# A change to a kernel

A Trainium2 kernel in raw Bass. Each change is traced through the code before it is run; then its result is given, and at the end why.

## The inputs

From the reference program:

~~~python
D_MODEL = 2048
BATCH = 1
SEQ = 256
DEPTH = 2
N_A_LAYERS = DEPTH // 2
N_B_LAYERS = DEPTH - N_A_LAYERS
SSM_WIDTH = D_MODEL // 2
SSM_GROUP = 16
SSM_GROUPS = SSM_WIDTH // SSM_GROUP
SSM_STATE = 64
DT_MIN = 0.001
DT_MAX = 0.1
N_HEADS = 16
HEAD_DIM = 128
N_KV_HEADS = 4
HEADS_PER_KV = N_HEADS // N_KV_HEADS
ATTN_WIDTH = N_HEADS * HEAD_DIM
KV_WIDTH = N_KV_HEADS * HEAD_DIM
N_BRANCH = 3
CMP_BLOCK = 32
CMP_STRIDE = 16
SEL_BLOCK = 64
N_SELECT = 16
WINDOW = 512
Q_BLOCK = 64
B_IN_WIDTH = ATTN_WIDTH * (1 + N_BRANCH) + N_BRANCH * N_HEADS
LN_EPS = 1e-5
DEEPNORM_ALPHA = (2 * DEPTH) ** 0.25
DEEPNORM_BETA = (8 * DEPTH) ** -0.25
MASK_VALUE = -1e30
FORCE_SCORE = 1e6
N_RET_HEADS = D_MODEL // (2 * HEAD_DIM)
N_NA_HEADS = D_MODEL // (2 * HEAD_DIM)
N_DIFF_HEADS = D_MODEL // (2 * HEAD_DIM)
N_X_HEADS = 4
X_HEAD_DIM = 128
N_MEM = 256
GRID_W = 64
NA_WIN_ROWS = 8
NA_WIN_COLS = 16
RET_CHUNK = 128
ATTN_BLOCK = 128
FFN_HIDDEN = -((-8 * D_MODEL) // (3 * 256)) * 256
def setup_inputs(seed=0):
    out = dict(first_inputs(seed))
    for name, value in second_inputs(seed + 1).items():
        if name != "x":
            out[name + "_2"] = value
    return out
def setup_inputs(seed=0):
    import zlib
    import numpy as np
    out = dict(_drawn_inputs(seed))
    spreads = {}
    factors = {'a_lam_re': 64.0,
     'a_lam_im': 48.056,
     'a_log_dt': 50.376,
     'a_b_re': 64.0,
     'a_b_im': 64.0,
     'a_c_re': 64.0,
     'a_c_im': 64.0,
     'a_b_glu': 8.0,
     'cmp_pos_k': 8.0,
     'cmp_pos_v': 8.0,
     'norm_xattn_g_2': 8.0,
     'norm_mem_g_2': 8.0,
     'norm_ffn_g_2': 2.766,
     'ret_out_g_2': 5.851,
     'na_q_g_2': 8.0,
     'na_k_g_2': 8.0,
     'na_rpb_2': 3.428,
     'diff_q_g_2': 7.781,
     'diff_k_g_2': 5.177,
     'lambda_k2_2': 3.317,
     'diff_out_g_2': 5.717,
     'xq_g_2': 8.0,
     'xk_g_2': 8.0}
    for name, (base, spread) in spreads.items():
        noise = np.random.default_rng([zlib.crc32(name.encode()), seed]).standard_normal(out[name].shape)
        drawn = base * np.exp(spread * noise) if base else spread * noise
        out[name] = jnp.asarray(drawn.astype(out[name].dtype))
    for name, factor in factors.items():
        out[name] = (out[name] * factor).astype(out[name].dtype)
    return out
~~~

## The kernel

This version passes the check below. Parts that the changes do not touch are left out, as marked.

~~~python
import math
from itertools import chain as join
from contextlib import ExitStack
import numpy as np
import concourse.bass as bass
from concourse import mybir
F32 = mybir.dt.float32
F32R = mybir.dt.float32r
ALU = mybir.AluOpType
ACT = mybir.ActivationFunctionType
AX_X = mybir.AxisListType.X
P = 128
D = 2048
T = 256
MT = T // P
FT = D // P
SLOTS = 4
SPLIT_SLOTS = 2
# ... lines 19 to 36 left out
XH = 4
# ... lines 38 to 40 left out
DEPTH = 2
# ... lines 42 to 67 left out
class Dense:
    def __init__(self, plan, src, kt, cols, blocks, chunks, style, iters=1, hidden=False, joined=False, order=None):
        self.src, self.kt, self.cols, self.blocks, self.style = src, kt, cols, blocks, style
# ... lines 71 to 82 left out
    def block(self, c, b):
        return self.block0 + c * self.blocks + b
    def blocks_before(self, i, c, b):
        return i * (self.body * self.blocks) + self.block(c, b)
# ... lines 87 to 94 left out
def program(nc, a, out):
    ctx = ExitStack()
    with ctx:
        def sb(name, *shape, dt=F32):
            return ctx.enter_context(nc.sbuf_tensor(name, list(shape), dt))
        def ps(name, *shape):
            return ctx.enter_context(nc.psum_tensor(name, list(shape), F32))
        def sem(name):
            return ctx.enter_context(nc.semaphore(name))
# ... lines 104 to 109 left out
        with ExitStack() as over:
            hidH = over.enter_context(nc.sbuf_tensor("hidH", [P, FFN_PARTS[0], T], F32R))
# ... lines 112 to 114 left out
        with ExitStack() as over:
            over.enter_context(nc.sbuf_tensor("below_gates", [P, 10752], F32))
            gateH = over.enter_context(nc.sbuf_tensor("gateH", [P, FT, NGATE], F32R))
            gateL = over.enter_context(nc.sbuf_tensor("gateL", [P, FT, NGATE], F32R))
        with ExitStack() as over:
            over.enter_context(nc.sbuf_tensor("below_lows", [P, 8192], F32))
            outL = over.enter_context(nc.sbuf_tensor("outL", [P, FT, T], F32R))
        with ExitStack() as over:
            over.enter_context(nc.sbuf_tensor("below_gelu", [P, 10752], F32))
            geluL = over.enter_context(nc.sbuf_tensor("geluL", [P, 8, T], F32R))
        with ExitStack() as over:
            over.enter_context(nc.sbuf_tensor("below_heads", [P, 10752], F32))
            headL = over.enter_context(nc.sbuf_tensor("headL", [P, NH, T], F32R))
        xoH, xoL = hidH[:, 8:8 + XH, :], hidH[:, 12:12 + XH, :]
# ... lines 129 to 132 left out
        probT = sb("probT", P, 2, 512)
# ... lines 134 to 136 left out
        earlier = sb("earlier", P, MT, T)
# ... lines 138 to 176 left out
        psA = ps("psA", P, 2, 512)
        psB = ps("psB", P, 512)
        psC = ps("psC", P, 512)
# ... lines 180 to 219 left out
        xqT = area(0, XH, T)
# ... lines 221 to 226 left out
        landed = [sem(f"weights_landed_{s}") for s in range(SLOTS)]
# ... lines 228 to 247 left out
        turned = sem("tiles_turned")
# ... lines 249 to 257 left out
        probs_ready, probs_turned, probT_ready, o_ready, o_used = (
            sem("probs_ready"), sem("probs_turned"), sem("probT_ready"), sem("o_ready"), sem("o_used"))
        branch_summed = sem("branch_summed")
        cross_highs = sem("cross_attention_highs_made")
# ... lines 262 to 286 left out
        def columns(w, kt, cols):
            v = w.rearrange("(t p) n -> p t n", p=P)
            return lambda j, k=0: v[:, k * kt:(k + 1) * kt, bass.ts(j, cols)]
# ... lines 290 to 303 left out
        kv_mem = [(feat(a["w_xkv_2"][l], 0, XH, joined=False), tok(a["w_xkv_2"][l], 1, 1, 4)) for l in range(DEPTH)]
# ... lines 305 to 330 left out
        def tail(l):
            xq = feat(a["w_xq_2"][l], 0, XH)
            xo = tok(a["w_xo_2"][l], 0, 4, 1)
# ... lines 334 to 342 left out
            return xq, xo, parts
# ... lines 344 to 348 left out
        def attn(q, k, K, v, mode, bias=None, gate=None, halves=1, **more):
            return dict(q=q, k=k, K=K, v=v, mode=mode, bias=bias, gate=gate, halves=halves,
# ... lines 351 to 371 left out
                    part.append(u)
                nsa[hh].append(part)
        nsa_units = [u for half in nsa for part in half for u in part]
        na = [attn(nqT[:, h, :], nkT[:, h, :], T, lambda t, o, h=h: nv[:, t, h * DH:(h + 1) * DH], "bias",
                   table[:, h, :].rearrange("p (q k) -> p q k", q=MT), fin="copy", to=nqT[:, h, :], q_head=h)
# ... lines 377 to 383 stand in the diff
                    held=c == 0, joins=c == 1, halves=2, fin="copy", to=dqT[:, 2 * h:2 * h + 2, :],
                    values_after=(c_v, h // 2))
               for h in range(H8) for c in range(2)]
        groups = units = 0
        for part in (*nsa[0], *nsa[1], na, xat[0], dif, xat[1]):
            for u in part:
                u["n"], u["group"] = units, groups
# ... lines 391 to 394 left out
        def q_pairs(v, n, means=(psA[:, 0, :], psA[:, 1, :])):
            return [dict(x=v[:, k:k + 2, :], wide=False, rows=True, factor=q_factor[:, MT * k:MT * (k + 2)],
                         means=means) for k in range(0, n, 2)]
        norm_mem = [u for l in range(DEPTH) for u in pairs(mem_kT[:, l], XH, C_XK + l)]
        norm_ret = pairs(rqT, H8, C_RET)
        norm_na = q_pairs(nqT, H8) + pairs(nkT, H8, C_NAK)
        norm_x = [q_pairs(xqT, XH, [acc[:, 2 * layers[l][0].pair(0) + 1, :]] * 2) for l in range(DEPTH)]
# ... lines 402 to 407 left out
        norm_do = [dict(x=dqT[:, 2 * h:2 * h + 2, :], h=h, wide=True, rows=False, group=dif[2 * h + 1]["group"],
                        squares=area(13312 + 512 * (h % 2), 2 * T),
                        means=dif_banks[0][:, 2 * h:2 * h + 2] if h < EARLY else
                        psC[:, 2 * (h - EARLY):2 * (h - EARLY) + 2],
                        spread=dif_banks[h % 2][:, T:2 * T], roots=dif_roots[:, 2 * h:2 * h + 2]) for h in range(H8)]
        DIF_STEPS = [1] * 12 + [2, 2, 1, 1, 1, 1, 1]
        def mean_bank(u):
            return u["means"][u["n"] % 2] if u["rows"] else psA[:, u["n"] % 2, :]
# ... lines 416 to 426 left out
        scaled_later = {id(ph) for l in range(DEPTH) for ph in
                        (layers[l][0], *(x for pair in layers[l][2] for x in pair))} | {id(ph) for ph in (ab_rk, ab_rv, ab_nq, ab_nk, ab_nv, ab_rg, c_q, c_k, c_v)}
        cross_units = {id(layers[l][1]): xat[l] for l in range(DEPTH)}
        inputs_at = {id(s5_glu): (geluH, geluL), id(b_out): (hidH, headL), id(ab_out): (hidH, outL), id(c_out): (hidL, outL)}
        for _, xo_, parts_ in layers:
            inputs_at[id(xo_)] = (xoH, xoL)
# ... lines 433 to 459 left out
        def take_left(act, ph, i, c, dst):
            act.wait_ge(blocks_done, ph.blocks_before(i, c, ph.blocks))
            first = 2 * ph.pair(c)
            act.copy(dst, acc[:, first:first + 2, 0:T]).then_inc(left_out, 1)
# ... lines 464 to 469 left out
        def drain_chunk(eng, ph, i, c, fn):
            eng.wait_ge(blocks_done, ph.blocks_before(i, c, ph.blocks))
# ... lines 472 to 518 left out
        block = ctx.enter_context(nc.Block())
        @block.sync
        def _(sp):
            sp.dma_start(ldt2[64:96, :], a["a_log_dt"][0].rearrange("(j h) -> j h", h=2)).then_inc(ldt_landed, 16)
            def fetch(src, ph, slot, number, first):
                if first >= SLOTS:
                    sp.wait_ge(l_made, number * 2 - 2 * (SLOTS - 1))
                if first - SLOTS in W1_BLOCKS:
                    sp.wait_ge(blocks_done, first - SLOTS + 1)
                dst = ring[:, slot, :]
                if ph is not None:
                    dst = dst.rearrange("p (t n) -> p t n", t=ph)
                sp.dma_start(dst, src).then_inc(landed[slot], 16)
            def stream(ph):
                for i in range(ph.iters):
                    for c in range(ph.body):
                        for b in range(ph.blocks):
                            n = ph.block(c, b)
                            fetch(ph.src(i, c, b), ph.kt, n % SLOTS, ph.blocks_before(i, c, b), n)
            def stream_w1(ph, w):
                for b in range(2):
                    n = ph.block0 + b
                    fetch(w.rearrange("(j p) n -> p j n", p=P)[:, b * 16:(b + 1) * 16, :], 16, n % SLOTS, n, n)
            at = s5_u
            for k in range(2):
# ... lines 544 to 546 left out
                fetch(at.src(0, 0, k), at.kt, k, k, k)
            for dst, src in rows[ACT_ROWS:]:
                sp.dma_start(dst, src).then_inc(consts_landed, 16)
            for n in range(2, SLOTS):
# ... lines 551 to 567 left out
            def stream_tail(l):
                xq, xo, parts = layers[l]
# ... lines 570 to 582 left out
        def _(pool):
# ... lines 584 to 652 left out
            def phase(q):
# ... lines 654 to 665 left out
                pool.tensor_tensor(cos, cos, sin, ALU.subtract).then_inc(phase_ready, 1)
# ... lines 667 to 695 left out
            for hh in range(2):
                for r in range(1, BRANCHES):
                    for u in nsa[hh][r]:
                        pool.wait_ge(o_used, u["group"] + 1)
# ... lines 700 to 726 left out
        def _(pe):
# ... lines 728 to 730 left out
            def turn_steps(call, src, rms=None):
                for k in range(FT // 2):
# ... lines 733 to 745 left out
                    ins.then_inc(turned, 1)
                    if k % 2 == 1:
                        yield
            def turn_chunk(call, ph, i, c):
                j = i * ph.body + c
                pe.wait_ge(drained[ph.pair(c)], ph.pair_uses(i, c) + 1)
                for k in (2 * j, 2 * j + 1):
# ... lines 753 to 759 left out
                    ins.then_inc(turned, 1)
            def turn_piece(call, k):
# ... lines 762 to 770 left out
                ins.then_inc(turned, 1)
# ... lines 772 to 787 left out
            def spread_rows(rms):
                pe.wait_ge(rstd_ready, rms + 1)
                to_rows(psA[:, 0, 0:T], rstd).then_inc(row_spread, 1)
            def one_block(ph, i, c, b, turn_call=None, splits=(), hidden_before=None, late=None, tiles=None):
# ... lines 792 to 795 left out
                lows = ph.blocks_before(i, c, b) * 2
                half = ph.kt // 2
                pe.wait_ge(l_made, lows + 1)
                s = ph.block(c, b) % SPLIT_SLOTS
                high, low = (w[:, s, :].rearrange("p (t n) -> p t n", t=ph.kt) for w in (wH, wL))
                if ph.style == "tok":
                    last_k = ph.blocks * ph.kt - 1
                    if i == 0 and c == 0 and splits:
                        pe.wait_ge(act_l, split_steps(splits[0]) + b + 1)
                    if i == 0 and c == 0 and ph.hidden:
                        pe.wait_ge(hid_l, hidden_before + ph.kt // 2 * (b + 1))
                    for t in range(ph.kt) if tiles is None else tiles:
                        k = b * ph.kt + t
                        if t == half:
                            pe.wait_ge(l_made, lows + 2)
                        if c == 0 and id(ph) in cross_units:
                            pe.wait_ge(o_used, cross_units[id(ph)][t]["group"] + 1)
                        for m in range(MT):
                            rows = slice(m * P, (m + 1) * P)
                            for n, (x, w) in enumerate(((xH, high), (xH, low), (xL, high))):
                                ins = pe.matmul(pair[:, m, :], x[:, ph.order[b] * ph.kt + t, rows], w[:, t, :],
# ... lines 817 to 819 left out
                    if tiles is not None and tiles[-1] != ph.kt - 1:
                        return
                elif ph.joined:
                    bank = pair[:, b, :]
                    for t in range(ph.kt):
# ... lines 825 to 832 left out
                        ins = pe.matmul(bank[:, T:2 * T], low[:, t, :], xH[:, t, :], start=False,
                                        stop=t == ph.kt - 1)
                        if t == half - 1:
                            ins.then_inc(halves_done, 1)
                else:
                    for f in range(ph.cols // P):
                        dst = pair[:, 0, (b + f) * T:(b + f + 1) * T]
                        for t in range(ph.kt):
# ... lines 841 to 844 left out
                            for n, (x, w) in enumerate(((xH, high), (xL, high), (xH, low))):
                                ins = pe.matmul(dst, w[:, t, f * P:(f + 1) * P], x[:, t, :],
                                                start=t == 0 and n == 0,
                                                stop=t == ph.kt - 1 and n == 2)
# ... lines 849 to 851 left out
            def glu_half(c, k):
# ... lines 853 to 856 left out
                pe.wait_ge(l_made, 2 * ph.block(c, 0) + 1 + k)
                pe.wait_ge(act_l, split_steps(S_GELU) + 1 + k)
                s = ph.block(c, 0) % SPLIT_SLOTS
                high, low = (w[:, s, :].rearrange("p (t n) -> p t n", t=ph.kt) for w in (wH, wL))
                half = ph.kt // 2
                for f in range(ph.cols // P):
                    for t in range(half * k, half * (k + 1)):
                        for n, (x, w) in enumerate(((geluH, high), (geluL, high), (geluH, low))):
                            ins = pe.matmul(banks[:, f, :], w[:, t, f * P:(f + 1) * P], x[:, t, :],
                                            start=t == 0 and n == 0, stop=t == ph.kt - 1 and n == 2)
# ... lines 867 to 906 left out
                for j in range(2 * MT):
                    ins = pe.matmul(mean_bank(u)[:, j:j + 1], score[:, n % 2, j * P:(j + 1) * P], mean_of[:, 0:1],
                                    start=True, stop=True)
                ins.then_inc(mean_ready, 1)
            def cross_scores(xq, u):
# ... lines 912 to 917 stand in the diff
                ins.then_inc(scores_ready, 1)
# ... lines 919 to 935 stand in the diff
                xq, xo, _ = layers[l]
                u, means = xat[l], norm_x[l]
                blocks = block_steps(xq, TURN_XA[l], late)
                next(blocks)
                next(blocks)
                spread_rows(RMS_XA[l])
                next(blocks)
                query_means(means[0])
                cross_scores(xq, u[0])
                cross_scores(xq, u[1])
                next(blocks)
# ... lines 947 to 956 stand in the diff
                cross_turn(u[3])
                cross_out(u[2])
                cross_out(u[3])
                dense_turned(xo, TURN_FFN[l], tiles=(2, 3))
            def head_means(part):
                for t in range(len(part) + 2):
# ... lines 963 to 974 left out
                    if 0 <= t - 1 < len(part) and not part[t - 1]["rows"]:
# ... lines 976 to 980 left out
                        to_rows((psB, psC)[k % 2], head_rms[:, k % 2, :]).then_inc(spread_ready, 1)
            def attend(part):
                for t in range(len(part) + 3):
                    if t < len(part):
# ... lines 985 to 990 left out
                        for m, at, K in spans(u):
                            ins = pe.matmul(psA[:, n % 2, at:at + K], u["q"][:, m * P:(m + 1) * P],
# ... lines 993 to 995 left out
                    if 0 <= t - 1 < len(part) and not part[t - 1]["held"]:
                        u = part[t - 1]
                        n, g, K = u["n"], u["group"], u["K"]
                        pe.wait_ge(probs_ready, g + 1)
                        if g >= 1:
                            pe.wait_ge(probT_ready, g)
                        for m, at, K in spans(u):
                            for kt in range(-(-K // P)):
                                w = min(P, K - kt * P)
                                to = kt * T + (0 if "causal" in u and kt == 1 else m * P)
                                ins = pe.transpose(psB[0:w, to:to + P],
                                                   score[:, n % 2, at + kt * P:at + kt * P + w], ident[:, :])
                        ins.then_inc(probs_turned, 1)
                    if 0 <= t - 2 < len(part) and not part[t - 2]["held"]:
                        u = part[t - 2]
                        g, K = u["group"], u["K"]
                        pe.wait_ge(probT_ready, g + 1)
                        if "values_after" in u:
                            await_chunk(pe, *u["values_after"])
                        if g >= 1:
                            pe.wait_ge(o_used, g)
                        kts = -(-K // P)
                        for o in range(u["halves"]):
                            for kt in range(kts):
                                w = min(P, K - kt * P)
                                first = P if "causal" in u and kt == 1 else 0
                                ins = pe.matmul(psC[:, o * T + first:(o + 1) * T], u["v"](kt, o),
                                                probT[0:w, g % 2, kt * T:(kt + 1) * T - first],
                                                start=kt == 0 and o == 0, stop=kt == kts - 1,
                                                skip_group_check=u["halves"] == 2)
# ... lines 1026 to 1040 left out
            def s5_turn(i):
# ... lines 1042 to 1044 left out
                for z in range(4):
                    ins = pe.transpose(psB[:, z * P:(z + 1) * P], wide_bc[:, z, :], ident[:, :])
                ins.then_inc(z_turned, 1)
            def s5_inputs(q):
# ... lines 1049 to 1053 left out
                for s in range(2):
                    for k in range(2):
                        rows_ = slice(32 * (j + k), 32 * (j + k + 1))
                        ins = pe.matmul(psA[:, k, s * T:(s + 1) * T], turned_bc[i % 2][rows_, s, :],
                                        uT[rows_, i, :], start=True, stop=True)
                ins.then_inc(bu_ready, 1)
            def s5_outputs(q):
# ... lines 1061 to 1064 left out
                for part in range(4):
                    for k in range(2):
                        rows_ = slice(32 * (j + k), 32 * (j + k + 1))
                        ins = pe.matmul(psC[rows_, (i % 2) * T:(i % 2 + 1) * T], turned_bc[i % 2][:, 2 + part // 2, rows_],
# ... lines 1069 to 1084 left out
            items = join(u_blocks, block_steps(s5_z), *(join(mem_turn(l), block_steps(kv_mem[l][0], TURN_MEM[l]),
                                                   block_steps(kv_mem[l][1])) for l in range(DEPTH)))
# ... lines 1087 to 1101 left out
            for s, (ph, src) in enumerate(zip(cmp_w1, (kcT, vcT))):
# ... lines 1103 to 1105 left out
                for b in range(ph.blocks):
                    n = ph.block0 + b
                    pe.wait_ge(landed[n % SLOTS], 16 * (n // SLOTS + 1))
                    for j in range(16):
                        at = 16 * b + j
                        ins = pe.matmul(psA[:, s, 0:(KVH + 1) * NCMP], ring[:, n % SLOTS, j * P:(j + 1) * P],
# ... lines 1112 to 1119 left out
            pe.matmul(psC[:, 0:2], mean_of[:, :], lam[:, 0:2], start=True, stop=True).then_inc(lam_sum, 1)
            pe.wait_ge(gate_l, 1)
            for k in range(FT):
                pe.matmul(psB[0:NGATE, :].rearrange("p (h t) -> p h t", h=2), gateH[:, k, :], act2[:, k, :, :],
# ... lines 1124 to 1187 left out
            def tail_pe(l):
                xq, xo, parts = layers[l]
                cross_attention(l, late_chunk(TURN_XA[l], (ab_out, c_out)[l]))
                for k, (ffn_in, ffn_out) in enumerate(parts):
                    if k == 0:
                        turned_blocks(ffn_in, TURN_FFN[l], RMS_FFN[l], late_chunk(TURN_FFN[l], xo), 3)
# ... lines 1194 to 1218 left out
            def dif_norms():
# ... lines 1220 to 1228 left out
                pe.wait_ge(o_used, norm_do[7]["group"] + 1)
# ... lines 1230 to 1241 left out
        @block.scalar
        def _(act):
# ... lines 1244 to 1251 left out
            def turn_steps(call, gain=None):
                for n in range(8 * call, 8 * call + 8):
                    act.wait_ge(turned, n + 1)
                    for f in range(2):
# ... lines 1256 to 1258 left out
                        act.activation(actH[:, k, :], bank, ACT.Identity, scale=scale).then_inc(turned_h, 1)
                    if n % 2 == 1:
                        yield
            def norm_out(call, l):
                for n in range(8 * call, 8 * call + 8):
                    act.wait_ge(turned, n + 1)
                    k = 2 * (n - 8 * call)
                    for f in range(2):
                        at = 16 * l + k + f
                        act.activation(ln_out[:, n % 4, f, :], turn_bank(n)[:, f * T:(f + 1) * T], ACT.Identity,
                                       bias=colsC[:, C_LNB + at:C_LNB + at + 1],
                                       scale=colsC[:, C_LNG + at:C_LNG + at + 1]).then_inc(ln_filled, 1)
                    if n % 2 == 0:
                        act.wait_ge(ln_filled, 2 * (8 * l + n - 8 * call) + 2)
                        act.copy(actH[:, k:k + 2, :], ln_out[:, n % 4, :, :]).then_inc(ln_high, 1)
            def split_piece(which, p):
                src, _, high, _ = SPLITS[which]
                act.activation(high[:, 4 * p:4 * p + 4, :], src[:, 4 * p:4 * p + 4, :], ACT.Identity).then_inc(act_h, 1)
            def split(which, ready=None):
                src, n, high, _ = SPLITS[which]
                for k in range(0, n, 4):
                    if ready is not None:
                        act.wait_ge(ready, k // 4 + 1)
                    act.activation(high[:, k:k + 4, :], src[:, k:k + 4, :], ACT.Identity)\
                        .then_inc(act_h, 1)
            def split_weights(slot, split_slot, number, landings, first, halves=(0, 1)):
                act.wait_ge(landed[slot], landings)
                for k in halves:
                    if first >= SPLIT_SLOTS:
                        act.wait_ge((halves_done, blocks_done)[k], number - (SPLIT_SLOTS - 1))
                    cols = slice(k * HALF, (k + 1) * HALF)
                    act.copy(wH[:, split_slot, cols], ring[:, slot, cols]).then_inc(h_made, 1)
            def split_at(n, halves=(0, 1)):
                split_weights(n % SLOTS, n % SPLIT_SLOTS, n, 16 * (n // SLOTS + 1), n, halves)
            def one_block(ph, i, c, b, fn):
                n = ph.block(c, b) + 1
                if n < plan["blocks"] and n not in W1_BLOCKS:
                    split_weights(n % SLOTS, n % SPLIT_SLOTS, ph.blocks_before(i, c, b) + 1,
                                  i * (16 * ph.body * ph.blocks // SLOTS) + 16 * (n // SLOTS + 1), n)
# ... lines 1298 to 1323 left out
            def row_factors(rms):
                act.wait_ge(row_spread, DEFERRED.index(rms) + 1)
                act.copy(row_factor, psA[:, 0, 0:T]).then_inc(row_kept, 1)
# ... lines 1327 to 1337 left out
            def cross_exp(u):
                n = u["n"]
                act.wait_ge(max_ready, n + 1)
                act.wait_ge(probs_turned, u["group"] - 1)
                for m in range(MT):
                    at = slice(m * T, (m + 1) * T)
                    act.activation(score[:, n % 2, at], psA[:, n % 2, at], ACT.Exp, bias=neg_max[:, n % 2, m:m + 1],
                                   scale=q_factor[:, MT * u["q_head"] + m:MT * u["q_head"] + m + 1],
                                   accum_out=denom[:, n % 2, m:m + 1]).then_inc(exp_ready, 1)
            def cross_probT(u):
# ... lines 1348 to 1357 stand in the diff
                blocks = block_steps(xq, xqT)
                next(blocks)
                next(steps)
                root_of_mean_square(RMS_XA[l], 0)
                next(blocks)
                row_factors(RMS_XA[l])
                next(blocks)
                query_square(xq, means[0], 0, u[0]["group"])
                query_root(means[0])
                split_at(xo.block(0, 0))
                cross_exp(u[0])
                cross_exp(u[1])
                take_left(act, xq, 0, 1, feat_slot(xq, xqT, 0, 1))
                cross_probT(u[0])
# ... lines 1372 to 1387 stand in the diff
                    next(turns)
                return turns
            def turned_blocks(ph, dst, steps, rms):
                blocks = block_steps(ph, dst)
                next(blocks)
# ... lines 1393 to 1424 left out
            def attend(part):
                for t in range(len(part) + 3):
# ... lines 1427 to 1435 left out
                    if 0 <= t - 1 < len(part) and not part[t - 1]["held"]:
                        u = part[t - 1]
                        g, K = u["group"], u["K"]
# ... lines 1439 to 1443 left out
                        act.copy(probT[0:w, g % 2, 0:size], psB[0:w, 0:size]).then_inc(probT_ready, 1)
# ... lines 1445 to 1451 left out
            split_at(0)
            for _ in turns:
                pass
            def small_numbers():
                act.wait_ge(cols_turned, 1)
                second = acc[:, 2 * s5_u.pair(1), :]
                act.copy(colsA[:, :], second[:, 0:P]).then_inc(cols_copied, 1)
                act.wait_ge(cols_copied, 1)
                act.activation(ssm[:, 0, :], colsA[:, A_DT:A_DT + 32], ACT.Exp).then_inc(step_sizes, 1)
                act.copy(colsB[:, :], second[:, P:2 * P]).then_inc(cols_copied, 1)
                act.copy(colsC[:, :], second[:, 2 * P:3 * P]).then_inc(cols_copied, 1)
# ... lines 1463 to 1484 left out
                for k in range(2):
                    cols = slice(k * D // 2, (k + 1) * D // 2)
                    for m in range(MT):
                        act.activation(hs[:, m, cols], hs[:, m, cols], ACT.Identity, scale=rstd[:, m:m + 1])\
                            .then_inc(scaled[m], 1)
                    yield
            def u_steps():
                numbers = small_numbers()
                next(numbers)
                for _ in block_steps(s5_u, lambda i, c, src: act.activation(
                        uT[:, bass.ds(i * 4 + 2 * c, 2), :], src, ACT.Identity)):
# ... lines 1496 to 1507 left out
            def s5_turned(i):
                act.wait_ge(z_turned, i + 1)
                act.copy(turned_bc[i % 2], psB[:, :].rearrange("p (a b) -> p a b", a=4)).then_inc(z_copied, 1)
# ... lines 1511 to 1524 left out
            def mem_v_out(dst):
                return lambda i, c, src: act.activation(dst[:, :, :], src, ACT.Identity)
            def mem_keep(ph, dst):
                if ph.style == "feat":
                    return block_steps(ph, lambda i, c, src: act.activation(
                        dst[:, 2 * c:2 * c + 2, :], src, ACT.Identity))
                return block_steps(ph, mem_v_out(dst) if ph is not kv_mem[-1][1] else None)
            items = join(
                u_blocks, block_steps(s5_z, lambda i, c, src: act.activation(
                    zT5[:, bass.ds(i * 4 + 2 * c, 2), :], src, ACT.Silu)),
                *(join(turn_steps(TURN_MEM[l], G_MEM + 16 * l), mem_keep(kv_mem[l][0], mem_kT[:, l]),
                       mem_keep(kv_mem[l][1], mem_v[:, l])) for l in range(DEPTH)))
# ... lines 1537 to 1569 left out
            for s, ph in enumerate(cmp_w1):
                dense(kv_slc[s], ksT[:, 2 * s:2 * s + 2, :])
                act.copy(mark[:, s:s + 1], consts[:, 0:1]).then_inc(h_made, 2 * ph.blocks)
# ... lines 1573 to 1580 left out
            act.copy(gateH[:, :, :], gate_w).then_inc(gate_h, 1)
            dense(kv[0])
            act.wait_ge(lam_sum, 1)
            act.activation(lam[:, 2:4], psC[:, 0:2], ACT.Exp, scale=float(P)).then_inc(lam_exp, 1)
# ... lines 1585 to 1589 left out
            act.copy(gate_T, psB[0:NGATE, 0:T]).then_inc(gate_left, 1)
# ... lines 1591 to 1596 left out
            def silu_z(k):
                def fn(i, c, src):
                    tile = 4 * i + 2 * c
                    if k > 0:
                        hh, r = divmod(k - 1, BRANCHES)
                        if r == 0:
                            act.wait_ge(o_used, nsa[hh][0][tile + 1]["group"] + 1)
# ... lines 1604 to 1653 left out
            def gate_steps():
# ... lines 1655 to 1662 left out
                act.wait_ge(o_used, na[3]["group"] + 1)
# ... lines 1664 to 1675 left out
            act.wait_ge(o_used, na[7]["group"] + 1)
# ... lines 1677 to 1679 left out
            def tail_act(l, turns):
                xq, xo, parts = layers[l]
                turns = cross_attention(l, turns)
                pairs_done = l * FFN_T // 2
                for part, (ffn_in, ffn_out) in enumerate(parts):
                    opens = part == 0
                    def cast(i, k):
                        n = ffn_in.block(0, k) + 4 * i
                        split_weights(n % SLOTS, n % SPLIT_SLOTS, n, 16 * (n // SLOTS + 1), n)
                    def hidden_high(i):
                        act.wait_ge(drained[ffn_in.pair(1)], ffn_in.pair_uses(i, 1) + 1)
                        act.activation(hidH[:, 2 * i:2 * i + 2, :], hid_f, ACT.Identity).then_inc(hid_h, 1)
# ... lines 1692 to 1723 left out
            def dif_square(u):
                act.wait_ge(o_used, u["group"] + 1)
# ... lines 1726 to 1735 left out
            def dif_norms():
# ... lines 1737 to 1746 left out
                dif_root(EARLY, 2, psC[:, 0:4])
# ... lines 1748 to 1759 left out
        @block.vector
        def _(dve):
# ... lines 1762 to 1797 left out
            def layer_norm(call, l, turn_call):
                mean_squares(call, xtok, True)
                for k in range(D // COLS):
                    for m in range(MT):
                        x = xtok[:, m, k * COLS:(k + 1) * COLS]
                        dve.tensor_scalar(x, x, moments[:, m, 0:1], rstd[:, m:m + 1], ALU.subtract, ALU.mult)\
                            .then_inc(ln_centred, 1)
                for n in range(8 * turn_call, 8 * turn_call + 8):
# ... lines 1806 to 1813 left out
                    dve.tensor_tensor(actL[:, k:k + 2, :], full, high.bitcast(F32), ALU.subtract).then_inc(turned_l, 2)
# ... lines 1815 to 1831 left out
            def turn_steps(call, gain=None):
                for n in range(8 * call, 8 * call + 8):
                    dve.wait_ge(turned_h, 2 * n + 2 - 16 * sum(call > at for at in TURN_LN))
                    for f in range(2):
# ... lines 1836 to 1838 left out
                        dve.scalar_tensor_tensor(out=actL[:, k, :], in0=bank, scalar=scale,
                                                 in1=actH[:, k, :].bitcast(F32), op0=ALU.mult,
                                                 op1=ALU.subtract).then_inc(turned_l, 1)
                    if n % 2 == 1:
                        yield
            def split_piece(which, p):
                src, _, high, low = SPLITS[which]
                at = slice(4 * p, 4 * p + 4)
                dve.wait_ge(act_h, piece_number(which, p) + 1)
                dve.tensor_tensor(low[:, at, :], src[:, at, :], high[:, at, :].bitcast(F32), ALU.subtract)\
                    .then_inc(act_l, 1)
            def split(which):
                src, n, high, low = SPLITS[which]
                for k in range(0, n, 4):
# ... lines 1853 to 1860 stand in the diff
                                      wH[:, split_slot, cols].bitcast(F32), ALU.subtract).then_inc(l_made, 1)
            def query_reciprocal(u):
                dve.wait_ge(hroot_ready, u["n"] + 1)
                chain.add(dve.reciprocal(u["factor"], u["factor"]))
                chain.settle()
            def cross_max(u):
                n, r = u["n"], q_factor[:, MT * u["q_head"]:MT * (u["q_head"] + 1)]
                dve.wait_ge(scores_ready, n + 1)
                dve.wait_ge(exp_ready, MT * (n - 1))
                dve.tensor_reduce(neg_max[:, n % 2, :], psA[:, n % 2, :].rearrange("p (m k) -> p m k", m=MT), AX_X,
# ... lines 1871 to 1875 left out
                f, s = factor[:, n % 2, :], score[:, n % 2, :].rearrange("p (m k) -> p m k", m=MT)
                dve.wait_ge(exp_ready, MT * (n + 1))
                chain.add(dve.reciprocal(f, denom[:, n % 2, :]))
                chain.settle()
                dve.tensor_tensor(s, s, f.unsqueeze(2).to_broadcast([P, MT, T]), ALU.mult).then_inc(probs_ready, 1)
# ... lines 1881 to 1887 stand in the diff
                u, means = xat[l], norm_x[l]
                blocks = block_steps(xq, xqT, RMS_XA[l])
                next(blocks)
                next(steps)
                for _ in last_stats:
                    pass
# ... lines 1894 to 1897 left out
                cross_max(u[0])
                cross_max(u[1])
                split_weights_after(xq, 0, 1, 1)
                cross_probs(u[0])
                cross_probs(u[1])
# ... lines 1903 to 1921 stand in the diff
                    row_scale(rms)
                if b == ph.blocks - 1 and ph.joined:
                    dst = feat_slot(ph, fn, i, c)
                    ins = add_right(dve, ph, i, c, dst, dst)
                    if id(ph) in scaled_later:
# ... lines 1927 to 1954 left out
            def head_norm(part):
                for t in range(len(part) + 2):
# ... lines 1957 to 1972 left out
                    x, r = u["x"], (psB, psC)[u["s"] % 2]
# ... lines 1974 to 1978 left out
            def attend(part):
                for t in range(len(part) + 3):
# ... lines 1981 to 2008 left out
                    if t < len(part):
                        u = part[t]
                        n, K = u["n"], u["K"]
                        src = psA[:, n % 2, :].rearrange("p (m k) -> p m k", m=MT)[:, :, 0:K]
                        s = score[:, n % 2, :].rearrange("p (m k) -> p m k", m=MT)[:, :, 0:K]
                        dve.wait_ge(scores_ready, n + 1)
                        if n >= 2:
                            dve.wait_ge(probs_turned, u["group"] - (0 if u["joins"] else 1))
                        if u["held"]:
                            dve.wait_ge(probs_ready, u["group"])
                        if "causal" in u:
                            ins = dve.scalar_tensor_tensor(
                                out=score[:, n % 2, P:2 * T], in0=psA[:, n % 2, P:2 * T], scalar=SCALE,
                                in1=u["bias"].rearrange("p m k -> p (m k)")[:, P:2 * T], op0=ALU.mult, op1=ALU.add)
                        elif "q_head" in u:
                            if "alibi_head" in u:
                                dve.wait_ge(alibi_ready, u["alibi_head"] + 1)
                            for m in range(MT):
                                r = q_factor[:, MT * u["q_head"] + m:MT * u["q_head"] + m + 1]
# ... lines 2028 to 2044 left out
                    if 0 <= t - 3 < len(part) and not part[t - 3]["held"]:
                        u = part[t - 3]
                        dve.wait_ge(o_ready, u["group"] + 1)
                        if u["fin"] == "gate":
                            await_chunk(dve, *u["output_after"])
                            dst = oT[:, u["h"], :] if u["r"] == 0 else zT[:, u["h8"], :]
                            ins = dve.tensor_tensor(dst, psC[:, 0:T], zT[:, u["h8"], :], ALU.mult)
                        elif u["halves"] == 2:
                            ins = dve.tensor_copy(u["to"], psC[:, :].rearrange("p (o t) -> p o t", o=2))
                        else:
                            ins = dve.tensor_copy(u["to"], psC[:, 0:T])
                        ins.then_inc(o_used, 1)
                    yield
            def residual(ph, factor_, statistics=True, turns=None, beside=None, ahead=0):
# ... lines 2059 to 2081 left out
                if ph.blocks == 1:
                    for k, (i, c) in enumerate(chunks):
                        if k > 0:
                            split_weights_after(ph, i, c, 0)
# ... lines 2086 to 2310 left out
            dve.tensor_tensor(gateL[:, :, :], gate_w, gateH[:, :, :].bitcast(F32), ALU.subtract).then_inc(gate_l, 1)
            keep(kv[0], v_slc)
            dve.wait_ge(gate_left, 1)
            dve.tensor_tensor(gate_T, gate_T, psB[0:NGATE, T:2 * T], ALU.add).then_inc(gate_added, 1)
# ... lines 2315 to 2377 left out
            def retention():
                for t in range(H8 + 1):
# ... lines 2380 to 2388 left out
                    if t >= 1:
                        dve.wait_ge(ro_ready, t)
                        dve.tensor_copy(rqT[:, t - 1, :], psC[:, 0:T]).then_inc(ro_copied, 1)
# ... lines 2392 to 2427 left out
            dve.wait_ge(o_used, na[-1]["group"] + 1)
# ... lines 2429 to 2431 left out
            def tail_dve(l, turns, last_stats):
                xq, xo, parts = layers[l]
# ... lines 2434 to 2437 left out
                for part, (ffn_in, ffn_out) in enumerate(parts):
# ... lines 2439 to 2447 left out
                    def hidden_low(i):
                        dve.wait_ge(drained[ffn_in.pair(1)], ffn_in.pair_uses(i, 1) + 1)
                        dve.wait_ge(hid_h, i + (pairs_done + 1))
                        dve.tensor_tensor(hidL[:, 2 * i:2 * i + 2, :], hid_f, hidH[:, 2 * i:2 * i + 2, :].bitcast(F32),
                                          ALU.subtract).then_inc(hid_l, 1)
# ... lines 2453 to 2492 left out
            def dif_scale(u):
                dve.wait_ge(spread_ready, u["s"] + 1)
                dve.wait_ge(o_used, u["group"] + 1)
# ... lines 2496 to 2549 left out
~~~

## The check

Each version is built for the chip and then run in the instruction-level simulator with its race detector on. The run must end, and the outputs must be finite and agree with the reference within bounds. A version can fail by a data race, a semaphore race, a deadlock, NaN or inf, wrong values, a read of memory that it has not written, or a refusal by the build. The simulator fills memory that was never written with NaN and refuses most reads of bytes that still belong to an earlier tile. The race detector takes semaphore waits and drains, with what follows from them, as order. Queue order serves between TensorE's matmuls and transposes, except in the row-tile case below; on another engine it does not order a compute instruction's write after an earlier compute instruction's read, whatever the distance. It also counts as data races, when nothing orders them, two engines on one PSUM bank and 32-partition quadrant, reads included; two matmuls from different row tiles of one tiling mode into one bank and quadrant; and two Pool instructions in which different Q7 cores both read or both write the same 16 partitions, the cores being counted from each operand's start partition. A wait on an engine's compute instruction covers its earlier compute instructions. Most reads of SBUF or PSUM bytes last written under another tensor's name are refused, padding included.

## Change 1, to the kernel above

~~~diff
--- before.py
+++ after.py
@@ -377,7 +377,8 @@
               for h in range(H8)]
         xat = [[attn(xqT[:, h, :], mem_kT[:, l, h, :], T,
                      lambda t, o, h=h, l=l: mem_v[:, l, t, h * DH:(h + 1) * DH], "plain",
-                     q_head=h) for h in range(XH)] for l in range(DEPTH)]
+                     q_head=h, turned=(psB[:, :], psA[:, 1, :])[h % 2], o=psC[:, (h % 2) * T:(h % 2 + 1) * T])
+                for h in range(XH)] for l in range(DEPTH)]
         dif = [attn(dqT[:, 2 * h + c, :], dkT[:, 2 * h + c, :], T,
                     lambda t, o, h=h: dv[:, t, h * T + o * DH:h * T + (o + 1) * DH], "bias",
                     bias=alibi[h % 2], q_head=2 * h + c, alibi_head=h, gate=lam[:, 7:8].to_broadcast([P, MT]) if c else None,
@@ -912,6 +913,8 @@
                 n = u["n"]
                 await_chunk(pe, xq, u["q_head"] // 2)
                 pe.wait_ge(exp_ready, MT * (n - 1))
+                if u["q_head"] == 3:
+                    pe.wait_ge(probT_ready, u["group"] - 1)
                 for m in range(MT):
                     ins = pe.matmul(psA[:, n % 2, m * T:(m + 1) * T], u["q"][:, m * P:(m + 1) * P], u["k"],
                                     start=True, stop=True)
@@ -919,17 +922,18 @@
             def cross_turn(u):
                 n = u["n"]
                 pe.wait_ge(probs_ready, u["group"] + 1)
-                pe.wait_ge(probT_ready, u["group"])
+                if u["q_head"] % 2 == 0:
+                    pe.wait_ge(probT_ready, u["group"] - u["q_head"] // 2)
                 for m in range(MT):
                     for kt in range(MT):
-                        ins = pe.transpose(psB[:, kt * T + m * P:kt * T + (m + 1) * P],
+                        ins = pe.transpose(u["turned"][:, kt * T + m * P:kt * T + (m + 1) * P],
                                            score[:, n % 2, m * T + kt * P:m * T + (kt + 1) * P], ident[:, :])
                 ins.then_inc(probs_turned, 1)
             def cross_out(u):
                 pe.wait_ge(probT_ready, u["group"] + 1)
-                pe.wait_ge(o_used, u["group"])
+                pe.wait_ge(o_used, u["group"] - min(u["q_head"], 1))
                 for kt in range(MT):
-                    ins = pe.matmul(psC[:, 0:T], u["v"](kt, 0), probT[:, u["group"] % 2, kt * T:(kt + 1) * T],
+                    ins = pe.matmul(u["o"], u["v"](kt, 0), probT[:, u["group"] % 2, kt * T:(kt + 1) * T],
                                     start=kt == 0, stop=kt == MT - 1)
                 ins.then_inc(o_ready, 1)
             def cross_attention(l, late):
@@ -947,10 +951,10 @@
                 cross_turn(u[0])
                 cross_turn(u[1])
                 cross_out(u[0])
+                cross_out(u[1])
                 query_means(means[1])
                 cross_scores(xq, u[2])
                 cross_scores(xq, u[3])
-                cross_out(u[1])
                 pe.wait_ge(hroot_ready, means[1]["n"] + 1)
                 one_block(xo, 0, 0, 0, tiles=(0, 1))
                 cross_turn(u[2])
@@ -1348,10 +1352,10 @@
                 g = u["group"]
                 act.wait_ge(probs_turned, g + 1)
                 act.wait_ge(o_ready, g - 1)
-                act.copy(probT[:, g % 2, :], psB[:, :]).then_inc(probT_ready, 1)
+                act.copy(probT[:, g % 2, :], u["turned"]).then_inc(probT_ready, 1)
             def cross_high(l, u):
                 act.wait_ge(o_ready, u["group"] + 1)
-                act.activation(xoH[:, u["q_head"], :], psC[:, 0:T], ACT.Identity).then_inc(cross_highs, 1)
+                act.activation(xoH[:, u["q_head"], :], u["o"], ACT.Identity).then_inc(cross_highs, 1)
             def cross_attention(l, steps):
                 xq, xo, _ = layers[l]
                 u, means = xat[l], norm_x[l]
@@ -1372,16 +1376,16 @@
                 cross_probT(u[1])
                 query_square(xq, means[1], 1, u[1]["group"] + 1)
                 cross_high(l, u[0])
+                cross_high(l, u[1])
                 query_root(means[1])
                 cross_exp(u[2])
-                cross_high(l, u[1])
                 cross_exp(u[3])
                 split_at(xo.block(1, 0), (0,))
                 cross_probT(u[2])
-                split_at(xo.block(1, 0), (1,))
                 cross_probT(u[3])
                 cross_high(l, u[2])
                 cross_high(l, u[3])
+                split_at(xo.block(1, 0), (1,))
                 turns = turn_steps(TURN_FFN[l], G_FFN + 16 * l)
                 for c in range(1, xo.body * xo.iters):
                     one_block(xo, 0, c, 0, None)
@@ -1853,8 +1857,8 @@
                     dve.wait_ge(act_h, split_steps(which) + k // 4 + 1)
                     dve.tensor_tensor(low[:, k:k + 4, :], src[:, k:k + 4, :], high[:, k:k + 4, :].bitcast(F32),
                                       ALU.subtract).then_inc(act_l, 1)
-            def split_weights(slot, split_slot, number):
-                for k in range(2):
+            def split_weights(slot, split_slot, number, halves=(0, 1)):
+                for k in halves:
                     cols = slice(k * HALF, (k + 1) * HALF)
                     dve.wait_ge(h_made, number * 2 + (k + 1))
                     dve.tensor_tensor(wL[:, split_slot, cols], ring[:, slot, cols],
@@ -1881,7 +1885,7 @@
             def cross_low(l, u):
                 h = u["q_head"]
                 dve.wait_ge(cross_highs, XH * l + h + 1)
-                dve.tensor_tensor(xoL[:, h, :], psC[:, 0:T], xoH[:, h, :].bitcast(F32), ALU.subtract)\
+                dve.tensor_tensor(xoL[:, h, :], u["o"], xoH[:, h, :].bitcast(F32), ALU.subtract)\
                     .then_inc(o_used, 1)
             def cross_attention(l, steps, last_stats):
                 xq, xo, _ = layers[l]
@@ -1903,19 +1907,20 @@
                 dst = feat_slot(xq, xqT, 0, 1)
                 by_row_factor(dst, add_right(dve, xq, 0, 1, dst, dst)).then_inc(drained[xq.pair(1)], 1)
                 cross_low(l, u[0])
+                cross_low(l, u[1])
                 query_reciprocal(means[1])
                 cross_max(u[2])
-                cross_low(l, u[1])
                 cross_max(u[3])
                 cross_probs(u[2])
                 cross_probs(u[3])
-                split_weights_after(xo, 0, 0, 0)
+                split_weights_after(xo, 0, 0, 0, (0,))
                 cross_low(l, u[2])
                 cross_low(l, u[3])
-            def split_weights_after(ph, i, c, b):
+                split_weights_after(xo, 0, 0, 0, (1,))
+            def split_weights_after(ph, i, c, b, halves=(0, 1)):
                 n = ph.block(c, b) + 1
                 if n < plan["blocks"] and n not in W1_BLOCKS:
-                    split_weights(n % SLOTS, n % SPLIT_SLOTS, ph.blocks_before(i, c, b) + 1)
+                    split_weights(n % SLOTS, n % SPLIT_SLOTS, ph.blocks_before(i, c, b) + 1, halves)
             def one_block(ph, i, c, b, fn, then=None, rms=None):
                 split_weights_after(ph, i, c, b)
                 if rms is not None:
~~~

### Trace

1. Hunks in order.
   - `xat`: each unit gains `turned` (psB for even heads, psA bank 1 for odd) and `o` (psC columns 0:T or T:2T).
   - PE `cross_scores`: head 3 also waits `probT_ready` >= group-1.
   - PE `cross_turn`: the `probT_ready` wait stays only for even heads, at group - q_head//2, and the target is `u["turned"]`.
   - PE `cross_out`: waits `o_used` >= group - min(q_head,1) and writes `u["o"]`.
   - PE order: `cross_out(u[1])` moves to directly after `cross_out(u[0])`.
   - Act `cross_probT` and `cross_high` read the new operands. `cross_high(u[1])` moves ahead of `query_root`, and weight half 1 moves after `cross_high(u[3])`.
   - DVE `split_weights` gains `halves`. `cross_low` reads `u["o"]`, `cross_low(u[1])` moves up, and half 1 is split last.

2. Numbering. Let g0 be the group of `u[0]`; g1 = g0+1, g2 = g0+2, g3 = g0+3. Counting eight-head halves over three branches as 48 units, `na` adds 8, so `xat[0]` has units 56..59. `dif` has 16 units in 8 groups (half of them held), so `xat[1]` has units 76..79. Both start even, so n % 2 equals q_head % 2 and odd heads score in psA bank 1, the bank where they are now turned. The count rests partly on unseen lists.

3. Does the transpose of `u[1]` into psA bank 1 destroy scores still needed? `cross_turn` waits `probs_ready` >= g1+1. The DVE raises that after `dve.wait_ge(exp_ready, MT * (n + 1))`, so Act's exponentials of bank 1 are done, and `cross_max` preceded them through `max_ready`. That wait closes it. The same holds for `u[3]`.

4. Can `cross_scores(u[3])` overwrite bank 1 before Act copies the turned `u[1]`? The new wait is `probT_ready` >= g3-1 = g1+1, which is the increment of `cross_probT(u[1])`. `cross_scores(u[2])` uses bank 0. Closed by the added line.

5. psB: `cross_turn(u[0])` waits `probT_ready` >= g0, meaning all earlier groups are copied. `cross_turn(u[2])` waits >= g2-1 = g0+1, meaning `u[0]` is copied. `u[1]` and `u[3]` do not touch psB. No fault here.

6. probT slots: `act.wait_ge(o_ready, g - 1)`. For g2 this is o_ready >= g0+1, so the matmuls of `u[0]` on slot g0%2 are finished. For g3 it is >= g1+1. Both hold.

7. psC, first pair. Both halves, columns 0:256 and 256:512 of fp32, sit in the same 2 KiB bank on all four quadrants. The skill page "PSUM — Partial Sum Buffer" states that a TensorE write and a ScalarE read on one bank and quadrant collide even at disjoint columns. Does anything order `cross_out(u[1])` against `cross_high(u[0])`?
   - PE before `cross_out(u[1])`: `probT_ready` >= g1+1, and `o_used` >= g1-1 = g0. The latter was already satisfied for `u[0]`'s own output; it says nothing of the reads of `u[0]`.
   - Act before `cross_high(u[0])`: `o_ready` >= g0+1, raised by the last matmul of `cross_out(u[0])`, hence before `cross_out(u[1])`.
   - Between `cross_probT(u[1])` and `cross_high(u[0])` Act runs `query_square(..., u[1]["group"] + 1)`, whose body is left out. Its wait might conceivably add order, so the first pair is not rested on alone.
   DVE's `cross_low(u[0])` waits `cross_highs`, XH*l+1, and again names no event of `cross_out(u[1])`.

8. psC, second pair. PE runs `cross_turn(u[2])`, `cross_turn(u[3])`, `cross_out(u[2])`, `cross_out(u[3])`. Act runs `cross_probT(u[2])`, `cross_probT(u[3])`, `cross_high(u[2])`, with nothing between the last two.
   - `cross_out(u[3])` needs `probT_ready` >= g3+1 and `o_used` >= g3-1 = g2, which is the count after `cross_low(u[1])`.
   - `cross_high(u[2])` needs only `o_ready` >= g2+1.
   When Act finishes the probT copy of `u[3]`, PE is released to write psC[:, T:2T] while Act goes straight on to read psC[:, 0:T] once `o_ready` holds. Neither waits for the other. The old wait `o_used` >= group (g3) would have demanded `cross_low(u[2])`; the change lowers it by one. Both bodies are printed whole, so this place is open and the overlap is likely in time too.

9. Does `cross_out(u[2])` also meet reads of `u[1]`? DVE runs `cross_low(u[1])` before `cross_probs(u[2])`, whose `probs_ready` gates `cross_turn(u[2])` on PE. A wait on an engine's compute instruction covers its earlier compute instructions, and `cross_low(u[1])` itself follows Act's `cross_high(u[1])`. Ordered.

10. Deadlock? PE `cross_out(u[1])` needs only Act's probT. Act `cross_high(u[1])` needs `o_ready` >= g1+1, which comes before `query_means(means[1])`. `query_root` then gets its means, and DVE's reciprocal, `cross_max(u[2])` and `cross_max(u[3])` follow. `one_block(xo, tiles=(0, 1))` needs `o_used` of `u[0]` and `u[1]`, both incremented by then, and the first weight half. No cycle appears.

11. Weight halves. Act makes half 0 before `cross_probT(u[2])` and half 1 after `cross_high(u[3])`. DVE waits h_made number*2+1 after `cross_probs(u[3])`, then number*2+2 after `cross_low(u[3])`. DVE's wait on `cross_highs` is met before Act's half 1. Counts run in order; wL slot reuse is guarded by Act's `halves_done` and `blocks_done` waits. Sound.

12. Later use of psA bank 1 and psC: `cross_out(u[3])` waits `probT_ready` >= g3+1, and the xo tiles (2, 3) wait `o_used` for `u[2]` and `u[3]`, so later PE writes follow those reads. Which banks `turn_bank` names is left out. The operands are legal: PE writes fp32 PSUM, Act copies 512 columns, DVE has one PSUM input.

13. Weighing: space, shapes, semaphore counts and the psA/psB reuse hold. The separate halves of psC remove byte overlap but not bank overlap, and the lowered `o_used` wait leaves PE's output of an odd head unordered with Act's read (and DVE's read) of the even head. The race detector is expected to report a PSUM bank conflict in psC, in `xat[0]` already; values in simulation might otherwise be right.

Verdict before the run: it fails with a data race (chance of passing: 4 in 100).

### Result

The version failed with a data race.

~~~text
PsumBankConflict: PSUM bank conflict (core 0): Activation READ(psC) and the earlier PE WRITE(psC) both use PSUM bank 7, partitions 0-31, and nothing orders them: the earlier instruction is PE instruction #8995 and engine Activation is only synchronized with PE instructions through #8993.
Prior Instruction I-11793 :  PE Matmult out=[dt.float32@psC_set+256:[[512, 128], [1, 256]]] in=[dt.float32@probT_set+768:[[1024, 128], [1, 256]], dt.float32@mem_v_set+640:[[2048, 128], [1, 128]]] start_tensor_calc=False stop_tensor_calc=True tile_size=(128, 128) tile_position=(0, 0)  update:S[o_ready]++1
Current Instruction I-25380 : ACT Activation wait:S[o_ready]>=57 out=[dt.float32r@hidH_set+2048:[[4096, 128], [1, 256]]] in=[dt.float32@psC_set:[[512, 128], [1, 256]], 0, 1, 0] func=ActivationFunctionType.Identity  update:S[cross_attention_highs_made]++1
~~~

## Trying a fix

Step 7 found this: PE #8995, at psC+256, ends `cross_out(u[1])`; Activation's `o_ready`>=57 is `cross_high(u[0])`, ordered only through #8993. Step 8's pair matches. Repair: both matmul groups precede either Act read, and both Act reads precede either `cross_low` read; DVE shares the bank.

~~~diff
--- before.py
+++ after.py
@@ -1355,5 +1355,5 @@
                 act.copy(probT[:, g % 2, :], u["turned"]).then_inc(probT_ready, 1)
             def cross_high(l, u):
-                act.wait_ge(o_ready, u["group"] + 1)
+                act.wait_ge(o_ready, u["group"] + 2 - u["q_head"] % 2)
                 act.activation(xoH[:, u["q_head"], :], u["o"], ACT.Identity).then_inc(cross_highs, 1)
             def cross_attention(l, steps):
@@ -1885,5 +1885,5 @@
             def cross_low(l, u):
                 h = u["q_head"]
-                dve.wait_ge(cross_highs, XH * l + h + 1)
+                dve.wait_ge(cross_highs, XH * l + h + 2 - h % 2)
                 dve.tensor_tensor(xoL[:, h, :], u["o"], xoH[:, h, :].bitcast(F32), ALU.subtract)\
                     .then_inc(o_used, 1)
~~~

Each pair now passes through bank 7 in turn: two outputs by PE, two reads by Act, two by DVE. `cross_out(u[2])` already waits for `cross_low(u[1])`. The larger counts come from instructions that need none of the reads that wait for them, so no cycle appears. The remaining risk is a hidden fault in the reuse of psA bank 1 or the moved weight half, where left-out lines matter; it looks small. Chance of passing: 88 in 100.

The patched version passed the check.

The run confirms that the pairwise order satisfies the race detector; the version was not run on a chip. It cures both head pairs, but no run tested the `cross_low` hunk alone. That `cross_out(u[2])` follows `cross_low(u[1])` comes from step 9's `probs_ready` chain and from the `o_used` wait in `one_block(xo, tiles=(0, 1))`: its own `o_used` wait, 58-1 = 57, covers only `cross_low(u[0])`. Given up, as it must be while both outputs share one bank: `cross_high(u[0])` during `cross_out(u[1])`, and `cross_low(u[0])` during `cross_high(u[1])`.

## Why change 1 failed

The deciding rule is two engines per PSUM bank and quadrant, reads included, stated by the skill page on PSUM and enforced by the check. Before the change, `pe.wait_ge(o_used, u["group"])` made each output after head 0's wait for the preceding head's `cross_low`, which follows its `cross_high`. On a chip, overlapping accesses raise `PSUM_COLLISION` and mostly return wrong read data, disjoint columns included.

The trace in hindsight. The forecast before the first run was right. Steps 7 and 8 decided it: the shared psC bank and the `o_used` wait lowered by one. Step 7 held back because `query_square` is left out; the message shows that the call adds no order that covers the second head's output. Step 8's pair is the same fault later and was not reported by itself; the patched version orders it with the same two lines. The trace did not name the third pairing, DVE's `cross_low(u[0])` beside Act's `cross_high(u[1])`, which the patched version also orders. Step 2 rested on unseen lists for its unit count; the awaited `o_ready` count confirms group 56 for head 0 of `xat[0]`, while 76..79 for `xat[1]` stays unconfirmed.

To carry over. When a change places two outputs in separate columns of one PSUM bank and relaxes the reuse wait, check that the second TensorE write is still ordered with every other engine's read of the first, and those engines' reads with each other, by bank and quadrant and not by bytes.
